# A change to a kernel

A Trainium2 kernel in raw Bass. Each change is traced through the code before it is run; then its result is given, and at the end why.

## The reference

~~~python
import jax, jax.numpy as jnp
from jax import lax
import numpy as np
D_MODEL = 1024
BATCH = 1
SEQ = 1024
DEPTH = 1
HEAD_DIM = 64
FOX_HEADS = 8
DIL_GROUPS = ((128, 1), (512, 4), (2048, 16))
DIL_HEADS_PER_GROUP = 4
DIL_HEADS = DIL_HEADS_PER_GROUP * len(DIL_GROUPS)
D_FF = 4 * D_MODEL
ROPE_THETA = 500000.0
ROPE_DIM = HEAD_DIM // 4
Q_BLOCK = 128
EPS = 1e-6
NEG_INF = -1e30
FOX_W = FOX_HEADS * HEAD_DIM
DIL_W = DIL_HEADS * HEAD_DIM
DIL_OUT_W = DIL_HEADS_PER_GROUP * HEAD_DIM
IN_SPLIT_SIZES = (FOX_W, FOX_W, FOX_W, FOX_HEADS, DIL_W, DIL_W, DIL_W, D_MODEL, D_MODEL)
D_IN = sum(IN_SPLIT_SIZES)
kernel_name = 'hybrid_fox_dilated_gated_block'
def _rms_norm(x, g):
    xf = x.astype(jnp.float32)
    y = xf * lax.rsqrt(jnp.mean(xf * xf, axis=-1, keepdims=True) + EPS)
    return (y * g.astype(jnp.float32)).astype(x.dtype)
def _partial_rope(x, positions):
    half = ROPE_DIM // 2
    inv_freq = jnp.power(jnp.float32(ROPE_THETA), -jnp.arange(half, dtype=jnp.float32) * 2.0 / ROPE_DIM)
    ang = positions.astype(jnp.float32)[:, None] * inv_freq[None, :]
    cos = jnp.cos(ang)[None, :, None, :]
    sin = jnp.sin(ang)[None, :, None, :]
    xf = x.astype(jnp.float32)
    x1 = xf[..., :half]
    x2 = xf[..., half:ROPE_DIM]
    out = jnp.concatenate([x1 * cos - x2 * sin, x2 * cos + x1 * sin, xf[..., ROPE_DIM:]], axis=-1)
    return out.astype(x.dtype)
def _fox_attention(q, k, v, log_f):
    B, S, H, D = q.shape
    nb = S // Q_BLOCK
    scale = D ** -0.5
    F = jnp.cumsum(log_f, axis=1)
    F_k = jnp.transpose(F, (0, 2, 1))[:, :, None, :]
    k_pos = jnp.arange(S)
    q_blocks = jnp.swapaxes(q.reshape(B, nb, Q_BLOCK, H, D), 0, 1)
    F_blocks = jnp.swapaxes(F.reshape(B, nb, Q_BLOCK, H), 0, 1)
    def one_block(args):
        q_blk, F_blk, i = args
        s = jnp.einsum('bqhd,bkhd->bhqk', q_blk, k, preferred_element_type=jnp.float32) * scale
        s = s + jnp.transpose(F_blk, (0, 2, 1))[..., None] - F_k
        q_pos = i * Q_BLOCK + jnp.arange(Q_BLOCK)
        mask = k_pos[None, :] <= q_pos[:, None]
        s = jnp.where(mask[None, None], s, NEG_INF)
        p = jax.nn.softmax(s, axis=-1)
        return jnp.einsum('bhqk,bkhd->bqhd', p.astype(v.dtype), v)
    out = lax.map(one_block, (q_blocks, F_blocks, jnp.arange(nb)))
    return jnp.swapaxes(out, 0, 1).reshape(B, S, H, D)
def _dilated_group(q, k, v, window, dilation):
    B, S, H, D = q.shape
    L = S // dilation
    W = window // dilation
    blk = W
    Lp = -(-L // blk) * blk
    nb = Lp // blk
    N = B * dilation
    scale = D ** -0.5
    def to_sub(t):
        t = jnp.transpose(t.reshape(B, L, dilation, H, D), (0, 2, 1, 3, 4)).reshape(N, L, H, D)
        t = jnp.pad(t, ((0, 0), (0, Lp - L), (0, 0), (0, 0)))
        return t.reshape(N, nb, blk, H, D)
    def with_prev(t):
        prev = jnp.pad(t[:, :-1], ((0, 0), (1, 0), (0, 0), (0, 0), (0, 0)))
        return jnp.concatenate([prev, t], axis=2)
    qs = to_sub(q)
    k2 = with_prev(to_sub(k))
    v2 = with_prev(to_sub(v))
    s = jnp.einsum('nbqhd,nbkhd->nbhqk', qs, k2, preferred_element_type=jnp.float32) * scale
    a = jnp.arange(blk)
    kk = jnp.arange(2 * blk)
    bidx = jnp.arange(nb)
    diff = blk + a[:, None] - kk[None, :]
    key_idx = bidx[:, None] * blk - blk + kk[None, :]
    mask = ((diff >= 0) & (diff <= W))[None, :, :] & (key_idx >= 0)[:, None, :]
    s = jnp.where(mask[None, :, None], s, NEG_INF)
    m = jnp.max(s, axis=-1, keepdims=True)
    p = jnp.exp(s - m)
    denom = jnp.sum(p, axis=-1, keepdims=True)
    lse = (m + jnp.log(denom))[..., 0]
    out = jnp.einsum('nbhqk,nbkhd->nbqhd', (p / denom).astype(v.dtype), v2)
    out = out.reshape(N, Lp, H, D)[:, :L]
    out = jnp.transpose(out.reshape(B, dilation, L, H, D), (0, 2, 1, 3, 4)).reshape(B, S, H, D)
    lse = jnp.transpose(lse, (0, 1, 3, 2)).reshape(N, Lp, H)[:, :L]
    lse = jnp.transpose(lse.reshape(B, dilation, L, H), (0, 2, 1, 3)).reshape(B, S, H)
    return out, lse
def _dilated_mixture(q, k, v):
    outs, lses = [], []
    for g, (window, dilation) in enumerate(DIL_GROUPS):
        sl = slice(g * DIL_HEADS_PER_GROUP, (g + 1) * DIL_HEADS_PER_GROUP)
        o, lse = _dilated_group(q[:, :, sl], k[:, :, sl], v[:, :, sl], window, dilation)
        outs.append(o)
        lses.append(lse)
    outs = jnp.stack(outs, axis=0)
    alpha = jax.nn.softmax(jnp.stack(lses, axis=0), axis=0)
    return jnp.sum(alpha[..., None].astype(outs.dtype) * outs, axis=0)
def setup_inputs(seed: int = 0) -> dict:
    key = jax.random.key(seed)
    ks = jax.random.split(key, 12)
    f32 = jnp.float32
    def nrm(k, shape, fan_in):
        return jax.random.normal(k, shape, f32) * (fan_in ** -0.5)
    return {
        'x': jax.random.normal(ks[0], (BATCH, SEQ, D_MODEL), f32),
        'norm_attn_g': 1.0 + 0.02 * jax.random.normal(ks[1], (DEPTH, D_MODEL), f32),
        'w_in': nrm(ks[2], (DEPTH, D_MODEL, D_IN), D_MODEL),
        'b_forget': 2.0 + 0.5 * jax.random.normal(ks[3], (DEPTH, FOX_HEADS), f32),
        'w_branch_a': nrm(ks[4], (DEPTH, FOX_W, D_MODEL), FOX_W),
        'w_branch_b': nrm(ks[5], (DEPTH, DIL_OUT_W, D_MODEL), DIL_OUT_W),
        'w_out': nrm(ks[6], (DEPTH, D_MODEL, D_MODEL), D_MODEL),
        'norm_mlp_g': 1.0 + 0.02 * jax.random.normal(ks[7], (DEPTH, D_MODEL), f32),
        'w_up': nrm(ks[8], (DEPTH, D_MODEL, D_FF), D_MODEL),
        'w_down': nrm(ks[9], (DEPTH, D_FF, D_MODEL), D_FF),
        'norm_final_g': 1.0 + 0.02 * jax.random.normal(ks[10], (D_MODEL,), f32),
    }
def reference(x, norm_attn_g, w_in, b_forget, w_branch_a, w_branch_b, w_out,
              norm_mlp_g, w_up, w_down, norm_final_g):
    B, S, _ = x.shape
    positions = jnp.arange(S)
    split_points = [int(v) for v in np.cumsum(IN_SPLIT_SIZES)[:-1]]
    for l in range(DEPTH):
        h = _rms_norm(x, norm_attn_g[l])
        proj = h @ w_in[l]
        qa, ka, va, fa, qb, kb, vb, ga, gb = jnp.split(proj, split_points, axis=-1)
        log_f = jax.nn.log_sigmoid(fa.astype(jnp.float32) + b_forget[l].astype(jnp.float32))
        oa = _fox_attention(qa.reshape(B, S, FOX_HEADS, HEAD_DIM),
                            ka.reshape(B, S, FOX_HEADS, HEAD_DIM),
                            va.reshape(B, S, FOX_HEADS, HEAD_DIM), log_f)
        qb = _partial_rope(qb.reshape(B, S, DIL_HEADS, HEAD_DIM), positions)
        kb = _partial_rope(kb.reshape(B, S, DIL_HEADS, HEAD_DIM), positions)
        ob = _dilated_mixture(qb, kb, vb.reshape(B, S, DIL_HEADS, HEAD_DIM))
        ya = oa.reshape(B, S, FOX_W) @ w_branch_a[l]
        yb = ob.reshape(B, S, DIL_OUT_W) @ w_branch_b[l]
        mixed = jax.nn.sigmoid(ga) * ya + jax.nn.sigmoid(gb) * yb
        x = x + mixed @ w_out[l]
        h = _rms_norm(x, norm_mlp_g[l])
        x = x + jnp.square(jax.nn.relu(h @ w_up[l])) @ w_down[l]
    return _rms_norm(x, norm_final_g)
_drawn_inputs = setup_inputs
def setup_inputs(seed=0):
    import zlib
    import numpy as np
    out = dict(_drawn_inputs(seed))
    spreads = {}
    factors = {'norm_attn_g': 6.822, 'norm_mlp_g': 8.932, 'norm_final_g': 8.483}
    for name, (base, spread) in spreads.items():
        noise = np.random.default_rng([zlib.crc32(name.encode()), seed]).standard_normal(out[name].shape)
        drawn = base * np.exp(spread * noise) if base else spread * noise
        out[name] = __import__('jax').numpy.asarray(drawn.astype(out[name].dtype))
    for name, factor in factors.items():
        out[name] = (out[name] * factor).astype(out[name].dtype)
    return out
~~~

## The kernel

This version passes the check below. Parts that the changes do not touch are left out, as marked.

~~~python
from contextlib import ExitStack
import concourse.bass as bass
from concourse import mybir
ALU = mybir.AluOpType
ACT = mybir.ActivationFunctionType
BF16 = mybir.dt.bfloat16
F32 = mybir.dt.float32
F32R = mybir.dt.float32r
AX_X = mybir.AxisListType.X
P = 128
D = 1024
S = 1024
KC = D // P
HD = 64
HALF = 512
EPS = 1e-6
BIG = 1e30
FOX_HEADS = 8
FOX_W = FOX_HEADS * HD
# ... lines 20 to 22 left out
COL_QB = COL_FA + FOX_HEADS
COL_KB = COL_QB + DIL_W
COL_VB = COL_KB + DIL_W
# ... lines 26 to 30 left out
N_DIL = 2 * len(DILATIONS)
N_FOX = FOX_HEADS // 2
# ... lines 33 to 36 left out
STEPS = 16
BLOCKS = STEPS // 2
MIX = N_DIL + N_FOX
UP = 16
OUT_ORDER = (0, 4, 1, 5, 2, 6, 3, 7)
NB = UP + 32
# ... lines 43 to 75 left out
G_SIG = {x: 4 + i + 1 for i, x in enumerate(x for n in range(NG + 1) for x in gate_sigmoids(n))}
G_SLOT = {"11": (0, 0), "21": (1, 1), "22": (2, 2), "12": (3, 4)}
# ... lines 78 to 84 stand in the diff
def form_of(n):
    return n if n < UP else UP + (n - UP) // 2
N_FORM = form_of(NB - 1) + 1
def last_use(u, j):
    return PRODUCT[u if u < UP else 2 * u - UP + 1, j]
PRODUCT = {x: len(G_PRODUCT) + i + 1 for i, x in enumerate(x for n in range(NB + 1) for x in block_products(n))}
# ... lines 91 to 94 left out
A_FORM = {x: len(G_FORM) + i + 1 for i, x in enumerate(A_FORMS)}
H_FORMS = [(w, k) for k in range(3) for w in ("b11", "b21", "t2")]
H_FORMS += [("b11", 3), ("t13", 0), ("t13", 1), ("t13", 2), ("b21", 3), ("t2", 3), ("t13", 3), ("t4b", 0), ("t4b", 1),
# ... lines 98 to 104 stand in the diff
         if NB - 4 <= x[0] < NB]
def final_events(n):
    return [i for i, (q, what) in enumerate(FINAL) if n == (q if what == "11" else q + 1)]
# ... lines 108 to 191 left out
def build(nc, x, g_attn, w_in, b_forget, w_branch, w_out, g_mlp, w_up, w_down, g_final, rope, f_rows, r_rows, m_rows, a_rows, x_mid, hidden, sg, out):
# ... lines 193 to 199 left out
    with ExitStack() as ctx:
        def sb(name, shape, dt):
            return ctx.enter_context(nc.sbuf_tensor(name, shape, dt))
        def sem(name):
            return ctx.enter_context(nc.semaphore(name))
        base = nc.bump_sbuf(212 * 1024)[0]
        def at(name, shape, dt, kb):
            return nc.alloc_sbuf_tensor_at(name, shape, dt, offset=base + kb * 1024)
        hspl = at("hspl", [P, 2, KC, S], F32R, 0)
# ... lines 209 to 226 left out
        FORM_KB = (64, 80, 96, 0, 16, 32, 48)
        dn_b = [at(f"dn_b{j}", [P, 2, 2, 2, HALF], F32R, FORM_KB[j]) for j in range(7)]
        dn_raw = [at(f"dn_raw{j}", [P, 2, 2, 2, HALF], F32, FORM_KB[j]) for j in range(7)]
        f_sq = at("f_sq", [P, 4, HALF], F32, FORM_KB[P1])
        f_acc = at("f_acc", [P, 1024], F32, FORM_KB[P6])
        f_g = at("f_g", [P, 1024], F32, FORM_KB[P6] + 4)
        y_tile = [at(f"y{i}", [P, 1024], F32, FORM_KB[(P2, P5, P7, P4)[i // 2]] + 4 * (i % 2))[:] for i in range(8)]
# ... lines 234 to 239 stand in the diff
        gate_old = at("gate_old", [P, 1024], F32, 180)
        raw_b = [at(f"raw_b{i}", [P, 768], F32, 168 + 3 * i) for i in range(2)]
        wsp_b = [at(f"wsp_b{i}", [P, 2, 768], F32R, 184 + 6 * i) for i in range(2)]
        sgl = [at(f"sgl{i}", [P, 2, 1024], F32, 196 + 8 * i) for i in range(2)]
# ... lines 244 to 247 left out
        mean_w = sb("mean_w", [P, P], F32)
# ... lines 249 to 255 left out
        xrstd = sb("xrstd", [P, KC], F32)
# ... lines 257 to 261 left out
        PS = [ctx.enter_context(nc.psum_tensor(f"ps{i}", [P, 1024], F32)) for i in range(4)]
# ... lines 263 to 286 left out
        def evacuated(u, g):
# ... lines 288 to 290 left out
            ends = (u, g) in second or divmod(6 * u + g - 1, 6) in second
# ... lines 292 to 349 left out
        def ga_block(q, what):
            if what in ("a11", "a12"):
                return a_raw_t[q % 2][0][:, ("a11", "a12").index(what), :]
            if what in ("s2", "s1"):
                return a_raw_t[q % 2][1][:, ("s2", "s1").index(what), :]
            return spare[q % 2][:, {"a21": 0, "s3": 0, "a22": 1, "s4": 2}[what], :]
        og = keep[:, 0:6144].rearrange("p (g c) -> p g c", g=3)
        ob = keep[:, 6144:8192]
        def dil_out(g, pair):
# ... lines 359 to 364 stand in the diff
        left, right = slice(0, HALF), slice(HALF, 2 * HALF)
        def ps_bank(i):
            return PS[i // 2][:, (i % 2) * HALF:(i % 2 + 1) * HALF]
        def bank_a(q):
            return ps_bank(q % 2)
        def bank_c(q):
            return ps_bank(2 + q % 4)
# ... lines 372 to 379 left out
        def a_part(n, j, part, k):
            b, i = form_place(j)
            cols = k * P if n < UP else k * 256 + n % 2 * P
# ... lines 383 to 397 left out
        u12, t2 = kp[:, 5, left], kp[:, 5, right]
        t3 = kp[:, 6, right]
        u21, t4 = kp[:, 7, left], kp[:, 7, right]
# ... lines 401 to 421 left out
        xlo = sem("xlo")
# ... lines 423 to 439 left out
        qk_done = sem("qk_done")
        max_done = sem("max_done")
# ... lines 442 to 453 left out
        norm_ok = sem("norm_ok")
# ... lines 455 to 458 left out
        y_scaled = sem("y_scaled")
        y_pool = sem("y_pool")
# ... lines 461 to 466 stand in the diff
        sgl_in = [sem(f"sgl_in{i}") for i in range(2)]
        br_hi = sem("br_hi")
# ... lines 469 to 482 left out
        h_sum = sem("h_sum")
# ... lines 484 to 523 left out
        fsq = sem("fsq")
        facc = sem("facc")
        fmean = sem("fmean")
# ... lines 527 to 529 left out
        ft_done = sem("ft_done")
        y_ok = sem("y_ok")
# ... lines 532 to 534 left out
        def _(sp):
            def load_chunk(slot, src, dst=None):
                dst = raw[slot][:, :] if dst is None else dst[:, :]
                n = src.shape[1] * src.shape[2]
                sp.dma_start(dst[:, 0:n].rearrange("p (k c) -> p k c", k=src.shape[1]), src).then_inc(w_in_s[slot], 16)
# ... lines 540 to 842 left out
            for n in range(UP + 3, NB):
# ... lines 844 to 847 left out
                    for j in D_ORDER:
                        load_form(c + 1, j)
# ... lines 850 to 856 stand in the diff
                    sp.wait_ge(y_ok, sum(x not in Y_POOL for x in range(n + 1)))
                sp.dma_start(out_t[:, i, :], y_tile[i]).then_inc(y_out, 16)
            sp.wait_ge(y_out, 16 * 8)
        @block.gpsimd
        def _(pool):
# ... lines 862 to 884 left out
                step(pool.affine_select(out=dil_bias[:, m, :], in_=dil_bias[:, m, :], compare_op=ALU.is_ge, fill=BIG,
                                        base=0, pattern=[[-1, P]], channel_multiplier=1))
# ... lines 887 to 892 stand in the diff
                pool.tensor_tensor(y_tile[Y_ORDER[n]], y_tile[Y_ORDER[n]], f_g[:], ALU.mult).then_inc(y_pool, 1)
        N_CONST = 8 + 2 + 1 + 1 + 2 + 1
        @block.tensor
        def _(pe):
            def products_by_chunk(ps, w, mv, ready, n0):
                for k in range(KC):
                    pe.wait_ge(ready, n0 + k + 1)
                    for half in range(2):
                        cols = slice(half * HALF, (half + 1) * HALF)
# ... lines 902 to 905 left out
            def split_products(ps, w, mv, ks):
                ins = None
                for half in range(2):
                    cols = slice(half * HALF, (half + 1) * HALF)
# ... lines 910 to 926 left out
            def forget_products(half, k):
                cols = slice(half * HALF, (half + 1) * HALF)
                pe.wait_ge(xlo, 8 * half + k + 1)
# ... lines 930 to 933 left out
            def first_chunks(half):
                if half:
                    pe.wait_ge(xlo, KC)
# ... lines 937 to 948 left out
            def project(u, g, a, b):
                c = CH0 + 3 * u + g // 2
                cols = slice((g % 2) * HALF, (g % 2 + 1) * HALF)
# ... lines 952 to 968 left out
            def scores(G):
                t, s = divmod(G, STEPS)
                h = head_of(s)
                tiles = tiles_of(G)
# ... lines 973 to 1010 left out
            def inverse_rows(f):
                pe.wait_ge(inv_done, f + 1)
                pe.wait_ge(on_done, BLOCKS * (N_DIL + f + 1) - (1 if f < N_FOX - 1 else 0))
                pe.transpose(inv_bank, rowinv[:, f * STEPS:(f + 1) * STEPS], ident[:]).then_inc(inv_ok, 1)
# ... lines 1015 to 1039 left out
            def mixer_steps(first, last, between):
                for G in range(first, last + 2):
                    if G < last:
                        scores(G)
                    if G < last:
                        project_part(G, 0)
                    if first <= G - 1 < last:
                        transposes(G - 1)
                    if G == last:
                        between()
                    if G < last:
                        project_part(G, 1)
                    if G < last:
                        project_part(G, 2)
                    if G % 2 and first <= G - 3 < last:
                        if G % STEPS == 1 and first and G < last:
                            inverse_rows(G // STEPS - N_DIL - 1)
                        values((G - 3) // 2)
                    if G % STEPS in (1, 2) and G < last:
                        value_transposes(G // STEPS, G % STEPS - 1)
# ... lines 1060 to 1141 left out
            for m in range(N_GATE):
# ... lines 1143 to 1145 left out
                for a, ks in enumerate((range(4), range(4, 6))):
# ... lines 1147 to 1158 left out
                    for k in ks:
                        pe.wait_ge(br_lo, k + 1)
                        for half in range(2):
                            cols = slice(half * HALF, (half + 1) * HALF)
                            for n, (wp, mp) in enumerate(((0, 0), (0, 1), (1, 0))):
                                ins = pe.matmul(banks[a][:, cols], w_of(c)(wp, k), br_in[:, mp, k, cols],
                                                start=(k == ks[0] and n == 0), stop=(k == ks[-1] and n == 2),
                                                skip_group_check=True)
# ... lines 1167 to 1178 left out
            for n in range(KC):
# ... lines 1180 to 1192 left out
                else:
                    for k in range(KC):
                        for half in range(2):
                            cols = slice(half * HALF, (half + 1) * HALF)
                            for i, (wp, mp) in enumerate(((0, 0), (0, 1), (1, 0))):
                                ins = pe.matmul(PS[n % 2][:, cols], w_of(c)(wp, k), h_at(mp, k)[:, cols],
                                                start=(k == 0 and i == 0), stop=(k == KC - 1 and i == 2),
                                                skip_group_check=True)
# ... lines 1201 to 1222 left out
            def product(n, j):
# ... lines 1224 to 1258 left out
                for k in range(ks):
                    if n == 0:
                        pe.wait_ge(hf_lo, H_FORM[{P1: "b11", P2: "b21", P6: "t2", P5: "t13", P7: "t13", P4: "t4b",
                                                  P3: "t4b"}[j], k])
                    for m, (wp, mp) in enumerate(((0, 0), (0, 1), (1, 0))):
                        ins = pe.matmul(o, a_part(n, j, wp, k), b_block(n, j, mp, k), start=(first and k == 0 and m == 0),
                                        stop=(k == ks - 1 and m == 2), skip_group_check=True)
                ins.then_inc(done, 1)
            for n in range(NB + 1):
                for q, j in block_products(n):
                    product(q, j)
                    if (q, j) == (0, P6):
# ... lines 1271 to 1284 stand in the diff
                    if n - 3 in Y_POOL:
                        pe.wait_ge(y_scaled, Y_POOL.index(n - 3) + 1)
                    else:
                        pe.wait_ge(y_ok, sum(x not in Y_POOL for x in range(n - 2)))
# ... lines 1289 to 1297 stand in the diff
            def link(ins):
                chain[0] += 1
# ... lines 1300 to 1324 left out
            def raw_evacuate(u, g):
# ... lines 1326 to 1335 left out
                dst = k_raw if g < 2 else q_raw(u) if g < 4 else v_raw
# ... lines 1337 to 1376 left out
            def query_hi(B, n):
# ... lines 1378 to 1384 left out
                dst = row if n == 0 else 64 - row
                cols = slice(b // 2 * 2 * P, (b // 2 + 1) * 2 * P)
# ... lines 1387 to 1407 left out
            def inverse_rows(f):
                act.wait_ge(inv_ok, f + 1)
                after(act, inv_stored, 16 * f)
                act.copy(inv_rows[0:STEPS, :], inv_bank).then_inc(inv_out, 1)
# ... lines 1412 to 1427 left out
            def mixer_steps(first, last):
                for G in range(first, last + 3):
                    t, s = divmod(G, STEPS)
                    if first < G <= last:
                        for u, g in groups_ended(G):
                            raw_evacuate(u, g)
                    if G % 2 == 0 and first <= G - 4 < last:
                        if s == 2 and first and G < last:
                            inverse_rows(t - N_DIL - 1)
                        if G == STEPS * N_DIL + 2 and not first:
                            act.wait_ge(stat_t, 1)
                            act.copy(st_rows[0:64, :], PS[0][0:64, 0:3 * P]).then_inc(stat_out, 1)
                        out_part((G - 4) // 2)
                    if first < G <= last and groups_ended(G):
                        side_work(G - 1)
                    if G < last and G // 2 + 1 < BLOCKS * MIX:
                        query_hi(G // 2 + 1, G % 2)
                    if first <= G - 1 < last:
                        probs_hi(G - 1)
                    if G < last:
                        exps(G)
                        if s in (1, 2):
                            values_hi(t, s - 1)
                        if not groups_ended(G + 1):
                            side_work(G)
# ... lines 1453 to 1473 left out
            act.wait_ge(pv_done, BLOCKS * MIX)
            act.wait_ge(on_done, BLOCKS * MIX)
            def gate_form_hi(q, b):
                if b == 0:
                    act.wait_ge(a_in[q % 2], 64 * (q // 2 + 1))
                else:
                    act.wait_ge(a_sum, 4 * q + (0, 3, 4)[b])
                if q >= 2:
                    act.wait_ge(done, G_PRODUCT[q - 2, (P2, P5, P3)[b]])
                elif q == 1:
                    act.wait_ge(w_used, CH_BR)
                elif b == 0:
                    act.wait_ge(x_back[5], 16)
                src = spare[q % 2] if b == 2 else a_raw_t[q % 2][b]
                act.copy(a_hi_t[q % 2][b][:], src[:]).then_inc(a_hi, 1)
# ... lines 1489 to 1495 stand in the diff
                    j = ("t2", "t3", "t4").index(what)
                    ins = act.copy(gt_b[j][:, 0, :, :], gt_raw[j][:, 1, :, :])
                ins.then_inc(hf_hi, 1)
            def gate_s1(q):
                act.wait_ge(done, G_PRODUCT[q, P1])
                if q >= 1:
                    act.wait_ge(sig_ok, G_SIG[q - 1, "11"])
                act.copy(bank_11, bank_a(q)).then_inc(s1_ok, 1)
            def place_free(q, what):
# ... lines 1505 to 1507 left out
                elif gate_slot(q, what) < 4:
                    act.wait_ge(hf_lo, T_FORM["t1"])
# ... lines 1510 to 1531 left out
            def branch_hi(k):
                act.wait_ge(done, G_PRODUCT[NG - 1, (P6, P7, P4)[k // 2]])
                if k < 4:
                    act.wait_ge(norm_ok, k + 1)
                src = keep[:, k * 1024:(k + 1) * 1024] if k < 4 else ob[:, (k - 4) * 1024:(k - 3) * 1024]
                act.copy(br_in[:, 0, k, :], src).then_inc(br_hi, 1)
            C = CH0 + 3 * MIX
            act.wait_ge(raw_out, 6 * MIX + 4)
# ... lines 1540 to 1558 stand in the diff
            gate_s2(0)
            gate_form_hi(1, 1)
            t_hi("t4")
            for n in range(1, NG):
                more = n + 1 < NG
                gate_s1(n)
# ... lines 1565 to 1590 left out
            def mixed_hi(k):
                act.wait_ge(mixed_ok, k + 1)
                act.copy(hspl[:, 0, k, :], kp[:, k, :]).then_inc(m_hi, 1)
# ... lines 1594 to 1611 left out
            def h_hi(what, k):
# ... lines 1613 to 1618 left out
                elif what == "t2":
                    act.wait_ge(h_sum, T_OPS + 5 * k + 2)
                    ins = act.copy(up_b[2][:, 0, k, :], up_t2[:, 1, k, :])
                else:
                    e = ("t13", "t4b").index(what)
                    act.wait_ge(h_sum, T_OPS + 5 * k + (5, 3)[e])
# ... lines 1625 to 1797 left out
        def _(dve):
# ... lines 1799 to 1878 left out
            def query_lo(B):
                t, b = divmod(B, BLOCKS)
                row = 64 * (b % 2)
                cols = slice(b // 2 * 2 * P, (b // 2 + 1) * 2 * P)
# ... lines 1883 to 1892 left out
            def maxes(G):
# ... lines 1894 to 1899 left out
                dve.tensor_tensor_reduce(sc, sc, score_bias(G, n), 1.0, FMAX, ALU.add, ALU.min,
                                         stat(G, 0)).then_inc(max_done, 1)
            def probs_lo(G):
                for n, (a, b) in enumerate(units_of(G)):
                    u = units_before(G) + n
                    dve.wait_ge(pt_hi, u + 1)
                    dve.tensor_tensor(pt_tiles(G, 1, a, b),
                                      tr_bank(G, u)[:, 0:(b - a) * P].rearrange("p (j c) -> p j c", c=P),
                                      pt_tiles(G, 0, a, b).bitcast(F32), ALU.subtract).then_inc(pt_lo, 1)
            def inverses(f):
                dve.wait_ge(exp_done, STEPS * (N_DIL + f + 1))
                cols = slice(f * STEPS, (f + 1) * STEPS)
                dve.reciprocal(rowinv[:, cols], fox_stat[:, 1, cols]).then_inc(inv_done, 1)
            def outs(B):
                t, b = divmod(B, BLOCKS)
                row = 64 * (b % 2)
                dst = dil_out(t // 2, t % 2) if t < N_DIL else keep[:, (t - N_DIL) * 1024:(t - N_DIL + 1) * 1024]
# ... lines 1917 to 1920 left out
            def weigh(n):
                own = dil_out(*WIDE_ORDER[n])
                dve.wait_ge(wide_in[n % 2], 32 * (n // 2 + 1))
                dve.tensor_tensor(own, own, wide(n), ALU.mult).then_inc(weighted, 1)
            def sum_group(n):
                g, pair = SUM_ORDER[n]
                dst = dil_out(2, pair)
                dve.wait_ge(weighted, WIDE_ORDER.index((g, pair)) + 1)
                after(dve, comb_ok, n - 1)
                dve.tensor_tensor(dst, dst, dil_out(g, pair), ALU.add).then_inc(comb_ok, 1)
            def normalise(f):
                dve.wait_ge(inv_in, 32 * (f + 1))
                dve.wait_ge(on_done, BLOCKS * (N_DIL + f + 1))
                o = keep[:, f * 1024:(f + 1) * 1024]
                dve.tensor_tensor(o, o, inv_wide if f < N_FOX - 1 else inv_last[:, :], ALU.mult).then_inc(norm_ok, 1)
# ... lines 1936 to 1956 left out
            def mixer_steps(first, last):
                for G in range(first, last + 3):
                    t, s = divmod(G, STEPS)
                    if G % 2 == 0 and first <= G - 4 < last:
                        outs((G - 4) // 2)
                    jobs = side_work(G) if G < last else []
                    if G < last:
                        maxes(G)
                    for job in jobs[:1]:
                        job()
                    if first <= G - 1 < last:
                        probs_lo(G - 1)
                        if first and G > first and s == 0:
                            inverses(t - N_DIL - 1)
                    if G < last and G % 2 == 0 and G // 2 + 1 < BLOCKS * MIX:
                        query_lo(G // 2 + 1)
                    if s in (1, 2) and G < last:
                        values_lo(t, s - 1)
                    for job in jobs[1:]:
                        job()
                    if G < last and (t, s) in WEIGH_STEPS:
# ... lines 1978 to 1983 stand in the diff
            k_stack(0, 0)
            k_stack(0, 1)
# ... lines 1986 to 2001 left out
            for g in range(3):
                ins = dve.tensor_tensor(by_phase(mix_r[:, g, :], g), by_phase(mix_e[:, g, :], g), group_stat(g, 1), ALU.mult)
# ... lines 2004 to 2007 left out
            for g in range(3):
# ... lines 2009 to 2015 stand in the diff
                a = {x: ga_block(q, x) for x in ("a11", "a12", "a21", "a22", "s1", "s2", "s3", "s4")}
# ... lines 2017 to 2023 left out
                add(a["s3"], a["a11"], a["a21"], ALU.subtract).then_inc(a_sum, 1)
                add(a["s2"], a["s1"], a["a11"], ALU.subtract).then_inc(a_sum, 1)
                dve.wait_ge(a_sum, 4 * q + 3)
                add(a["s4"], a["a12"], a["s2"], ALU.subtract).then_inc(a_sum, 1)
            def gate_form_lo(q, b):
                dve.wait_ge(a_hi, G_FORM[q, b])
                dve.wait_ge(a_sum, 4 * q + 4)
                src = spare[q % 2] if b == 2 else a_raw_t[q % 2][b]
# ... lines 2032 to 2039 stand in the diff
                ins.then_inc(h_sum, 1)
                dve.wait_ge(h_sum, t_steps[0])
            def t_lo(what):
                dve.wait_ge(hf_hi, T_FORM[what])
                if what == "t1":
                    ins = add(hspl[:, 1, 0:4, HALF:2 * HALF], z, hspl[:, 0, 0:4, HALF:2 * HALF].bitcast(F32), ALU.subtract)
                else:
                    j = ("t2", "t3", "t4").index(what)
                    ins = add(gt_b[j][:, 1, :, :], gt_raw[j][:, 1, :, :], gt_b[j][:, 0, :, :].bitcast(F32), ALU.subtract)
                ins.then_inc(hf_lo, 1)
# ... lines 2050 to 2058 left out
                add(o, o, bank_c(q)).then_inc(c12_ok, 1)
            def branch_lo(k):
# ... lines 2061 to 2085 stand in the diff
            t_lo("t4")
            for n in range(1, NG):
# ... lines 2088 to 2110 left out
            def mixed_lo(c):
                dve.wait_ge(m_hi, c + 1)
                dve.tensor_tensor(hspl[:, 1, c, :], kp[:, c, :], hspl[:, 0, c, :].bitcast(F32), ALU.subtract).then_inc(m_lo, 1)
            for m in range(N_GATE):
                g = sgl[m % 2]
                dve.wait_ge(sgl_in[m % 2], 16 * (m // 2 + 1))
                for a in range(2):
# ... lines 2118 to 2121 left out
                    dve.tensor_tensor(g[:, a, :], g[:, a, :], branch_banks(m)[a][:], ALU.mult).then_inc(gmul, 1)
# ... lines 2123 to 2156 left out
            def form_lo(q, b):
# ... lines 2158 to 2160 left out
                dve.tensor_tensor(a_lo_t[q % 2][b][:], src[:], a_hi_t[q % 2][b][:].bitcast(F32),
                                  ALU.subtract).then_inc(a_lo, 1)
# ... lines 2163 to 2314 left out
            def dn_lo(c, j):
                dve.wait_ge(b_hi, D_FORM[c, j])
                add(dn_b[j][:, c % 2, 1, :, :], dn_raw[j][:, c % 2, 1, :, :], dn_b[j][:, c % 2, 0, :, :].bitcast(F32),
                    ALU.subtract).then_inc(b_lo, 1)
# ... lines 2319 to 2326 left out
            def dn_last(n, what):
                dve.wait_ge(done, PRODUCT[n, P5])
                if what == "12":
                    dve.wait_ge(c12_ok, NG + n + 1)
                else:
                    dve.wait_ge(c22_ok, NG + n + 1)
                o = dn_out(n, what)
                add(o, o, bank_c(n)).then_inc(fin12 if what == "12" else fin22, 1)
            def final_sum(i):
                half = int(FINAL[i][1][1]) - 1
                cols = (left, right)[half]
                dve.wait_ge(fsq, i + 1)
                if i == 0:
                    dve.wait_ge(table_in, 16 * (len(DILATIONS) + 1))
                    link(dve.memset(f_acc[:], 0.0))
                else:
                    dve.wait_ge(facc, i)
                add(f_acc[:, cols], f_acc[:, cols], f_sq[:, i % 4, :]).then_inc(facc, 1)
# ... lines 2345 to 2387 left out
            dn_add(UP + 1, "22")
            for n in range(UP + 2, NB + 1):
# ... lines 2390 to 2415 stand in the diff
                    for x in forms:
                        dn_lo(*x)
                    dn_add(n, "11")
                else:
# ... lines 2420 to 2453 stand in the diff
    from concourse.bass_utils import run_bass_kernel_spmd
    f = {k: np.asarray(v) for k, v in inputs.items()}
    half = HD // 8
# ... lines 2457 to 2461 left out
        for part in range(2):
# ... lines 2463 to 2492 left out
~~~

## The check

Each version is built for the chip and then run in the instruction-level simulator with its race detector on. The run must end, and the outputs must be finite and agree with the reference within bounds. A version can fail by a data race, a semaphore race, a deadlock, NaN or inf, wrong values, a read of memory that it has not written, or a refusal by the build. The simulator fills memory that was never written with NaN and refuses most reads of bytes that still belong to an earlier tile.

## Change 1, to the kernel above

~~~diff
--- before.py
+++ after.py
@@ -78,7 +78,7 @@
 GATE_STORES = (6, 6, 6, 3, 3, 1, 1, 2)
 T_ORDER = ("t2", "t1", "t3", "t4")
 T_FORM = {x: i + 1 for i, x in enumerate(T_ORDER)}
-T_OPS = 8
+T_OPS = 6
 N_HALF = 3 * (6 + 4) + 2
 def gate_slot(q, what):
     return G_SLOT[what][q % 2]
@@ -98,7 +98,8 @@
             ("t4b", 2), ("t4b", 3)]
 H_FORM = {x: len(T_FORM) + i + 1 for i, x in enumerate(H_FORMS)}
 Y_ORDER = (4, 5, 6, 7, 0, 1, 2, 3)
-Y_POOL = (2, 5)
+Y_POOL = (4,)
+Y_OUT = (0, 1, 2, 3, 5, 6, 4, 7)
 D_ORDER = (P1, P6, P2, P5, P7, P4, P3)
 D_FORM = {(c, j): 7 * c + i + 1 for c in range(8) for i, j in enumerate(D_ORDER)}
 FINAL = [x for n in range(NB - 4, NB + 1) for x in ((n - 1, "22"), (n - 1, "12"), (n - 1, "21"), (n, "11"))
@@ -234,6 +235,8 @@
         gt_b = [at(f"gt_b{j}", [P, 2, 4, HALF], F32R, 64 + 16 * j) for j in range(3)]
         gt_raw = [at(f"gt_raw{j}", [P, 2, 4, HALF], F32, 64 + 16 * j) for j in range(3)]
         t1_raw = at("t1_raw", [P, 4, HALF], F32, 128)
+        b11_raw = at("b11_raw", [P, 4, HALF], F32, 64)
+        b12_raw = at("b12_raw", [P, 4, HALF], F32, 196)
         stage4 = at("stage4", [P, 4, HALF], F32, 128)
         stage5 = sb("stage5", [P, HALF], F32)
         inv_last = at("inv_last", [P, 1024], F32, 206)
@@ -359,6 +362,8 @@
             return (og[:, g, :] if g < 2 else ob)[:, pair * 1024:(pair + 1) * 1024]
         kp = keep[:, :].rearrange("p (k c) -> p k c", k=KC)
         gate0 = (tmp[:, 4, :], tmp[:, 2, :])
+        def h_block(e, half):
+            return (hspl[:, part, 4 * e:4 * e + 4, half * HALF:(half + 1) * HALF].bitcast(F32) for part in range(2))
         def x_tile(i):
             return keep[:, i * 1024:(i + 1) * 1024]
         forget = [x_tile(i)[0:FOX_HEADS] for i in range(4, 8)]
@@ -461,6 +466,7 @@
         lexp_ok = sem("lexp_ok")
         alpha_f = sem("alpha_f")
         alpha_stored = sem("alpha_stored")
+        upper_ok = sem("upper_ok")
         wide_in = [sem(f"wide_in{i}") for i in range(2)]
         weighted = sem("weighted")
         comb_ok = sem("comb_ok")
@@ -850,7 +856,8 @@
                 if n == NB - 4:
                     sp.wait_ge(done, PRODUCT[NB - 5, P6])
                     sp.dma_start(f_g[:], g_final).then_inc(table_in, 16)
-            for n, i in enumerate(Y_ORDER):
+            for n in Y_OUT:
+                i = Y_ORDER[n]
                 if n in Y_POOL:
                     sp.wait_ge(y_pool, Y_POOL.index(n) + 1)
                 else:
@@ -887,6 +894,13 @@
             settle()
             step(pool.affine_select(out=dil_bias[:, 2, 0:64], in_=dil_bias[:, 2, 0:64], compare_op=ALU.is_ge, fill=BIG,
                                     base=63, pattern=[[0, 64]], channel_multiplier=-1))
+            pool.wait_ge(xlo, 2 * KC)
+            pool.wait_ge(qk_done, STEPS * (MIX - 1))
+            pool.wait_ge(max_done, STEPS * (MIX - 1))
+            for half, dst in enumerate((b11_raw, b12_raw)):
+                for k in range(4):
+                    hi, lo = (x[:, k, :] for x in h_block(0, half))
+                    pool.tensor_tensor(dst[:, k, :], hi, lo, ALU.add).then_inc(upper_ok, 1)
             pool.wait_ge(table_in, 16 * (len(DILATIONS) + 1))
             for k, n in enumerate(Y_POOL):
                 pool.wait_ge(y_scaled, k + 1)
@@ -1271,14 +1285,26 @@
                         mean_square()
                     if (q, j) == (0, P7):
                         spread_rstd()
-            def final_mean(part):
-                pe.wait_ge(facc, 15 + part)
-                for i in (range(4, 8), range(4))[part]:
-                    ins = pe.matmul(ps_bank(4 + part)[:, i:i + 1], f_acc[:, i * P:(i + 1) * P], mean_w[:, 0:1],
-                                    start=True, stop=True)
-                ins.then_inc(fmean, 1)
+            def sum_mean(part):
+                for j, i in enumerate((range(4, 8), range(4))[part]):
+                    pe.matmul(ps_bank(4 + part)[:, i:i + 1], f_acc[:, i * P:(i + 1) * P], mean_w[:, 0:1],
+                              start=(j == 0), stop=False, skip_group_check=True)
+            def square_mean(event, part, last):
+                pe.wait_ge(fsq, event + 1)
+                for j, i in enumerate((range(4, 8), range(4))[part]):
+                    ins = pe.matmul(ps_bank(4 + part)[:, i:i + 1], f_sq[:, event % 4, j * P:(j + 1) * P], mean_w[:, 0:1],
+                                    start=False, stop=last, skip_group_check=True)
+                return ins
+            pe.wait_ge(facc, 11)
+            sum_mean(0)
+            square_mean(13, 0, False)
+            square_mean(14, 0, True).then_inc(fmean, 1)
             pe.wait_ge(fin12, 4)
             for n, i in enumerate(Y_ORDER):
+                if n == 3:
+                    pe.wait_ge(facc, 13)
+                    sum_mean(1)
+                    square_mean(15, 1, True).then_inc(fmean, 1)
                 if n == 2:
                     pe.wait_ge(c21_ok, NB)
                 if n >= 3:
@@ -1289,9 +1315,6 @@
                 for c in range(KC):
                     ins = pe.transpose(PS[(1, 3, 0)[n % 3]][:, c * P:(c + 1) * P], kp[:, c, i * P:(i + 1) * P], ident[:])
                 ins.then_inc(ft_done, 1)
-                if n == 2:
-                    final_mean(0)
-                    final_mean(1)
         @block.scalar
         def _(act):
             chain = [0]
@@ -1489,7 +1512,7 @@
             def t_hi(what):
                 if what == "t1":
                     act.wait_ge(w_used, CH_BR)
-                act.wait_ge(h_sum, {"t2": 6, "t1": 4, "t3": 5, "t4": 8}[what])
+                act.wait_ge(h_sum, {"t2": 4, "t1": 2, "t3": 3, "t4": 6}[what])
                 if what == "t1":
                     ins = act.copy(hspl[:, 0, 0:4, HALF:2 * HALF], t1_raw[:])
                 else:
@@ -1540,19 +1563,19 @@
             split_hi(C + 3)
             for x in gate0:
                 act.activation(x, x, ACT.Sigmoid).then_inc(sig_ok, 1)
+            inverse_rows(N_FOX - 1)
+            t_hi("t2")
             gate_form_hi(0, 0)
-            inverse_rows(N_FOX - 1)
-            gate_form_hi(0, 1)
             act.wait_ge(w_used, C + 3)
             act.wait_ge(q_lo, BLOCKS * MIX)
             act.activation(gate_old[:, :], PS[0][:], ACT.Sigmoid).then_inc(sig_ok, 1)
+            gate_form_hi(0, 1)
             gate_form_hi(0, 2)
-            t_hi("t2")
             act.wait_ge(w_used, C + 4)
             act.wait_ge(x_back[7], 16)
             act.activation(gate_old[:, :], PS[1][:], ACT.Sigmoid).then_inc(sig_ok, 1)
+            gate_s1(0)
             t_hi("t1")
-            gate_s1(0)
             t_hi("t3")
             gate_form_hi(1, 0)
             gate_sigmoid(0, "11")
@@ -1978,6 +2001,8 @@
                         weigh(WEIGH_STEPS[t, s])
                     if G < last and (t, s) in SUM_STEPS:
                         sum_group(SUM_STEPS[t, s])
+                    if G == STEPS * MIX:
+                        right_block()
             split_lo(3)
             for n in range(4):
                 rotate(0, 0, 1, n)
@@ -2009,7 +2034,6 @@
                 ins = dve.tensor_tensor(alpha[:, g, :], mix_e[:, g, :], top, ALU.mult)
             ins.then_inc(alpha_f, 1)
             split_lo(CH0 + 3 * N_DIL + 5)
-            mixer_steps(STEPS * N_DIL, STEPS * MIX)
             def add(out, a, b, op=ALU.add):
                 return dve.tensor_tensor(out, a, b, op)
             def gate_sums(q):
@@ -2032,8 +2056,9 @@
                 add(a_lo_t[q % 2][b][:], src[:], a_hi_t[q % 2][b][:].bitcast(F32), ALU.subtract).then_inc(a_lo, 1)
             l2, l3, l4 = (x[:, 1, :, :] for x in gt_raw)
             z = t1_raw[:, :, :]
-            def h_block(e, half):
-                return (hspl[:, part, 4 * e:4 * e + 4, half * HALF:(half + 1) * HALF].bitcast(F32) for part in range(2))
+            def right_block():
+                dve.wait_ge(qk_done, STEPS * MIX)
+                t_step(add(l2, *h_block(1, 1)))
             t_steps = [0]
             def t_step(ins):
                 t_steps[0] += 1
@@ -2061,25 +2086,25 @@
                 dve.wait_ge(br_hi, k + 1)
                 src = keep[:, k * 1024:(k + 1) * 1024] if k < 4 else ob[:, (k - 4) * 1024:(k - 3) * 1024]
                 add(br_in[:, 1, k, :], src, br_in[:, 0, k, :].bitcast(F32), ALU.subtract).then_inc(br_lo, 1)
+            mixer_steps(STEPS * N_DIL, STEPS * MIX)
             C = CH0 + 3 * MIX
             dve.wait_ge(pv_done, BLOCKS * MIX)
-            t_step(add(l3, *h_block(0, 1)))
-            t_step(add(z, *h_block(0, 0)))
-            t_step(add(l2, *h_block(1, 1)))
+            dve.wait_ge(upper_ok, 8)
+            t_step(add(z, b12_raw[:, :, :], b11_raw[:, :, :], ALU.subtract))
             split_lo(C + 3)
-            t_step(add(z, l3, z, ALU.subtract))
-            t_step(add(l3, l2, l3, ALU.subtract))
+            t_step(add(l3, l2, b12_raw[:, :, :], ALU.subtract))
             t_step(add(l2, l2, z, ALU.subtract))
+            t_step(add(l4, *h_block(1, 0)))
             gate_sums(0)
+            t_step(add(l4, l4, l2, ALU.subtract))
             gate_form_lo(0, 0)
-            normalise(N_FOX - 1)
-            t_step(add(l4, *h_block(1, 0)))
-            t_step(add(l4, l4, l2, ALU.subtract))
             gate_form_lo(0, 1)
             t_lo("t2")
-            t_lo("t1")
+            normalise(N_FOX - 1)
+            dve.wait_ge(norm_ok, N_FOX)
             gate_form_lo(0, 2)
             gate_sums(1)
+            t_lo("t1")
             gate_form_lo(1, 0)
             t_lo("t3")
             gate_form_lo(1, 1)
@@ -2390,26 +2415,29 @@
                 forms = dn_forms(n)
                 u = form_of(n) + 1
                 more = u < N_FORM and n > UP + 1
+                ending = n > NB - 4
                 if n >= NB:
                     ends = final_events(n - 1)
+                    final_sum(ends[2])
                     dn_add(n - 1, "22")
                     dn_last(n - 1, "22")
-                    for i in ends[:2]:
-                        final_sum(i)
                     dn_add(n - 1, "12")
                     dn_last(n - 1, "12")
-                    for i in ends[2:]:
-                        final_sum(i)
                     dn_add(n - 1, "21")
+                    final_sum(ends[3])
                 elif n % 2 == 0:
                     form_lo(u - 1, 2)
                     if more:
                         sums(u, (1,))
                     if n > UP + 2:
                         dn_add(n - 1, "22")
+                    if ending:
+                        dn_last(n - 1, "22")
                     if more:
                         sums(u, (2,))
                     dn_add(n - 1, "12")
+                    if ending:
+                        dn_last(n - 1, "12")
                     if more:
                         sums(u, (3, 4))
                     dn_add(n - 1, "21")
@@ -2420,34 +2448,47 @@
                     for x in forms[:2]:
                         dn_lo(*x)
                     dn_add(n - 1, "22")
+                    if ending:
+                        dn_last(n - 1, "22")
                     if more:
                         form_lo(u, 0)
                     dn_add(n - 1, "12")
+                    if ending:
+                        dn_last(n - 1, "12")
                     if more:
                         form_lo(u, 1)
                     dn_add(n - 1, "21")
+                    if n == NB - 1:
+                        for i in final_events(n)[:2]:
+                            final_sum(i)
                     for x in forms[2:]:
                         dn_lo(*x)
                     dn_add(n, "11")
-                if NB > n > NB - 4:
-                    dn_last(n - 1, "22")
-                    dn_last(n - 1, "12")
-                for i in final_events(n) if n != NB - 1 else ():
+                for i in final_events(n) if n < NB - 1 else ():
                     final_sum(i)
-            for part, tiles in enumerate(((4, 5), (6, 7, 0, 1, 2, 3))):
+            def f_mean(part):
                 cols = (slice(4, 8), slice(0, 4))[part]
                 dve.wait_ge(fmean, part + 1)
                 dve.tensor_scalar(xstat[:, cols], ps_bank(4 + part)[:, cols], EPS, None, ALU.add).then_inc(fmean_out, 1)
+            def f_inverse(part):
+                cols = (slice(4, 8), slice(0, 4))[part]
                 dve.wait_ge(froot, part + 1)
                 dve.reciprocal(xrstd[:, cols], xstat[:, cols]).then_inc(frstd, 1)
                 dve.wait_ge(frstd, part + 1)
-                for i in tiles:
-                    n = Y_ORDER.index(i)
-                    if n in Y_POOL:
-                        continue
-                    dve.wait_ge(ft_done, n + 1)
-                    dve.scalar_tensor_tensor(out=y_tile[i], in0=PS[(1, 3, 0)[n % 3]][:], scalar=xrstd[:, i:i + 1],
-                                             in1=f_g[:], op0=ALU.mult, op1=ALU.mult).then_inc(y_ok, 1)
+            def y_scale(n):
+                i = Y_ORDER[n]
+                dve.wait_ge(ft_done, n + 1)
+                dve.scalar_tensor_tensor(out=y_tile[i], in0=PS[(1, 3, 0)[n % 3]][:], scalar=xrstd[:, i:i + 1],
+                                         in1=f_g[:], op0=ALU.mult, op1=ALU.mult).then_inc(y_ok, 1)
+            f_mean(0)
+            f_inverse(0)
+            for n in (0, 1, 2):
+                y_scale(n)
+            f_mean(1)
+            y_scale(3)
+            f_inverse(1)
+            for n in (5, 6, 7):
+                y_scale(n)
 def kernel(**inputs):
     import numpy as np
     import concourse.bacc as bacc
~~~

### Trace

1. The diff in order.
- `T_OPS` goes 8→6. `Y_POOL` goes (2,5)→(4,), and `Y_OUT` is new.
- New tensors are `b11_raw` (64..72 KB) and `b12_raw` (196..204 KB). `h_block` moves up and semaphore `upper_ok` is new.
- SP stores in `Y_OUT` order. GpSimd makes eight sums.
- PE's `final_mean` is split into `sum_mean` and `square_mean` on ps_bank 4 and 5.
- ACT's `t_hi` thresholds become 4/2/3/6, and its forms, `inverse_rows` and `gate_s1(0)` are reordered.
- DVE gains `right_block` at G=160, fewer t_steps, earlier `dn_last`, earlier sums 9 and 10, no sums 13..15, and a new y tail.

2. T values. The `h_sum` steps are now:
   - 1: l2=B22
   - 2: z=B12−B11
   - 3: l3=B22−B12
   - 4: l2=B22−z
   - 5: l4=B21
   - 6: l4−=l2

   The old code gave the same four values. `{"t2": 4, "t1": 2, "t3": 3, "t4": 6}` matches, and six steps agree with `T_OPS = 6`, so later thresholds `T_OPS + 5 * k + …` hold.

3. Does `right_block` run once, with its names defined? MIX=10, so STEPS*MIX=160. The first mixer call ends at G=98. The second covers 96..162 and now comes after `add`, `t_step` and `l2` are defined. It runs once.

4. GpSimd operands are SBUF F32 views, one [128,512] per input and output, with no PSUM, so they are legal. Its waits are `xlo` 16 and `qk_done` and `max_done` 144, all reached before the last head ends, with no dependence on GpSimd's sums. DVE waits `upper_ok` 8 before reading either tensor, and all eight increments come from one engine. The Trainium skill's GPSIMD page warns that cores do not wait for each other between instructions; no sum reads another's output, and DVE waits for all eight.

5. Is B12 overwritten before GpSimd reads it? `t_hi("t1")` writes `hspl[:, 0, 0:4, HALF:]` after `h_sum` 2, which DVE issues only after `upper_ok` 8. b11_raw (64..72) is overwritten by `gt_b[0][:, 0]` after `h_sum` 4, while its read is step 2. b12_raw's reads are steps 2 and 3. `t_hi("t2")`, which waits for 4, now precedes `gate_form_hi(0, 0)` on ACT, so form outputs come later. What the attention keeps at 64..80 and 196..204 KB is in left-out lines.

6. Do ACT and DVE wait in a circle? ACT runs `split_hi(C + 3)`, then `inverse_rows(3)`, then `t_hi("t2")`. DVE's `inverses(3)` falls at G=160 and its last outs at G=162. DVE then reaches `h_sum` 4 needing from ACT only `split_lo(C + 3)`, whose ACT half comes earlier. Then `gate_sums(0)` follows, form_lo(0,0) waits ACT's form_hi(0,0), and `t_lo("t2")` waits ACT's count 1. The `hf_hi` and `hf_lo` order stays t2,t1,t3,t4, and a_hi stays (0,0),(0,1),(0,2),(1,0). PE's place for the row transpose is not printed.

7. `gate_s1(0)` now precedes `t_hi("t1")`. It needs P1 = A11·B11, with form (0,0) and the left half only. It would hang only if PE issued a t1 product before P1; `D_ORDER` begins with P1, but the gate order is left out. DVE's form (0,2) needs ACT's, which precedes gate_s1. `gate_sums(1)` before `t_lo("t1")` has its first lines unseen.

8. `normalise(3)` moved and is followed by `dve.wait_ge(norm_ok, N_FOX)`, which replaces the completion that the following t_step used to supply. It waits for `inv_in`, fed from ACT's `inverse_rows`, which is now earlier.

9. Final events: idx 0=(44,11); 1..4; 5..8; 9=(46,22), 10=(46,12), 11=(46,21), 12=(47,11), 13=(47,22), 14=(47,12), 15=(47,21). DVE sums 0 at n=44, 1..4 at 45, 5..8 at 46, 9 and 10 at 47, and at n=48 `ends[2]`=11 and `ends[3]`=12. Thus facc reaches 13. Right half: sums up to 10, then squares 13 and 14 by PE after `facc` 11. Left half: sums up to 12, then square 15 after `facc` 13. Each event counts once.

10. Slots of `f_sq`: 13→1, 14→2, 15→3, and nothing later overwrites them. Event 15 reuses slot 3 from event 11, whose sum is facc 12. Sums 11 and 12 write f_acc's left half while `sum_mean(0)` reads 512..1023, so the bytes are disjoint.

11. PSUM bits. `start=(j == 0)` clears the bank's bits once. Columns j=1..3 then find clear bits and overwrite, and `square_mean` adds with start=False. That is the Trainium skill's PSUM idiom of first_mm only on the first matmul, with disjoint columns. Each part has its own bank.

12. Is ps_bank(4) free? It is bank_c(46) (2+46%4=4). facc 11 includes event 10, whose square follows `dn_last(46,"12")`, the last reader. ps_bank(5) is bank_c(47). It is written at n=3, after `fin12` 4 and after fsq 15, which covers both dn_last calls of 47.

13. Earlier `dn_last`. At n=45, after dn_add(44,"22"), it waits `done` at P5 of 44. No form DVE has yet to write serves q=44: `form_lo(u, 0)` there has u=31, for q=46 and 47. P5 precedes P7 in `D_ORDER`, though block_products is hidden. The n=48 path already did last-22 before add-12, so the values are independent.

14. Could sum 9 or 10 before `dn_add(47,"11")` hang? It waits fsq 10/11, which need the (46,22) and (46,12) results, both already added. A hang needs ACT to wait on block 11 of 47 before squaring 9; ACT's loop is not printed, so this stays the main deadlock suspicion without a supporting line.

15. y tail. PE: n=3 waits y_ok 1, n=4 2, n=5 3, n=6 4, n=7 y_scaled 1. DVE emits 0,1,2, then `f_mean(1)`, which needs fmean 2. PE posts that at n=3 before its y_ok wait, so there is no cycle. Then 3, `f_inverse(1)`, 5, 6, 7 follow. Tiles 4..7 use part 0 and tiles 0..3 part 1. `y_scale(3)` is tile 7, part 0, which is correct. Stores: n=5 waits y_ok 5, n=6 6, n=7 7, and n=4 waits y_pool 1, so all eight go out. ACT's scaling of n=4 needs frstd 2, and that wait is unseen.

16. Weighing. Values, counts, PSUM bits and bank ownership close. The riskiest new access is GpSimd's write to 64..72 and 196..204 KB during the last head, guarded on the write side by `pool.wait_ge(qk_done, STEPS * (MIX - 1))` with `max_done`, and on the read side by `dve.wait_ge(upper_ok, 8)`. Remaining doubts lie in unprinted ACT and layout lines. No fault is shown, so the forecast is a pass.

Verdict before the run: it passes the check (chance of passing: 73 in 100).

### Result

The version passed the check. It also gave the right result on a Trainium2 chip.

## Why change 1 passed

A near version gave wrong values:

~~~text
output 0 (1, 1024, 1024): relative error 1.317e+00 (under 2e-2 is asked for); farthest at (0, 100, 257): -116.36641693115234 for -36.64462661743164
~~~

From that version to this one (the hunks that bear on the fault; 16 others are left out):

~~~diff
--- before.py
+++ after.py
@@ -1273,7 +1287,7 @@
                         spread_rstd()
             def sum_mean(part):
-                for i in (range(4, 8), range(4))[part]:
+                for j, i in enumerate((range(4, 8), range(4))[part]):
                     pe.matmul(ps_bank(4 + part)[:, i:i + 1], f_acc[:, i * P:(i + 1) * P], mean_w[:, 0:1],
-                              start=True, stop=False, skip_group_check=True)
+                              start=(j == 0), stop=False, skip_group_check=True)
             def square_mean(event, part, last):
                 pe.wait_ge(fsq, event + 1)
~~~

The change was most easily broken in `sum_mean`. Its four one-column matmuls go to one PSUM bank and are added to later by `square_mean` with `start=False`. The PSUM page gives the rule: a first_mm matmul clears the has_written bits of the whole 2 KiB bank in the quadrants written. A later matmul without it adds where the bit is set and overwrites where it is clear. `start=(j == 0)` clears once. Columns 1 to 3 then find clear bits and overwrite, and all four bits stay set.

The near version had `start=True` on every column, so each column cleared its predecessors' bits and only the last kept its sum. The message reports row 100, which is tile 0: the first column of part 1. There `square_mean(15, 1, True)` replaced the accumulated sum, so one of the eight left-half blocks remained. The mean square came out too small and the output too large: -116.4 for -36.6, a factor of about 3.2, near the square root of 8. For part 0, columns 4 to 6 would keep only events 13 and 14 (the message does not show them).

The old `final_mean` also used `start=True` on each column, but with `stop=True` and no later addition. Clearing bits leaves the data, so it was safe.

The trace in hindsight. Step 11 decided it: it named the single `start`, the bits that columns 1 to 3 find clear, and the later additions. Recounting steps 9, 10, 12 and 15 gives the same numbers: `facc` ends at 13, and events 13 to 15 sit in slots 1 to 3. Banks 4 and 5 are bank_c(46) and bank_c(47). The `y_ok` thresholds are 1, 2, 3, 4 and the last store waits for 7. 

Steps 5, 6, 7, 13, 14 and 15 left points to unprinted lines: layout, gate and product order, ACT's squares and its scaling of n=4. The pass settles those for the checker, and the correct chip result supports them for that run. The closing step ranked GpSimd's writes as riskiest; the near version shows the PSUM bits were at least as exposed.

To carry over. When single-shot matmuls into columns of one PSUM bank become the start of an accumulation and the additions come only after all of them, check that only the first matmul in that bank and quadrant has the start flag, since each further one clears the bits of the columns before it.
